# A change to a kernel

A Trainium2 kernel in Tile. Each change is traced through the code before it is run; then its result is given, and at the end why.

## The inputs

From the reference program:

~~~python
D_MODEL = 1024
BATCH = 1
SEQ = 1024
DEPTH = 1
N_SB_HEADS = 8
SB_HEAD_DIM = 64
SB_WIDTH = N_SB_HEADS * SB_HEAD_DIM
POOL_WINDOWS = (2, 4, 8, 16)
N_POOL_GROUPS = len(POOL_WINDOWS)
POOL_GROUP_DIM = 128
POOL_WIDTH = N_POOL_GROUPS * POOL_GROUP_DIM
MIX_WIDTH = SB_WIDTH + POOL_WIDTH
IN_PROJ_WIDTH = 3 * SB_WIDTH + POOL_WIDTH
Q_BLOCK = 128
N_EXPERT_GROUPS = 4
EXPERTS_PER_GROUP = 4
N_EXPERTS = N_EXPERT_GROUPS * EXPERTS_PER_GROUP
TOP_K_IN_GROUP = 2
EXPERT_HIDDEN = 512
DEEPNORM_ALPHA = (2.0 * DEPTH) ** 0.25
DEEPNORM_BETA = (8.0 * DEPTH) ** -0.25
LN_EPS = 1e-5
N_MOD = 6
kernel_name = "hybrid_stickbreak_pool_hmoe_deepnorm_adaln"
_drawn_inputs = setup_inputs
def setup_inputs(seed: int = 0) -> dict:
    key = jax.random.key(seed)
    ks = jax.random.split(key, 20)
    f32 = jnp.float32
    n = lambda k, shape, s: jax.random.normal(k, shape, f32) * s
    d = D_MODEL
    w_in = n(ks[4], (DEPTH, d, IN_PROJ_WIDTH), d ** -0.5)
    v_cols = jnp.zeros((IN_PROJ_WIDTH,), f32).at[2 * SB_WIDTH:3 * SB_WIDTH].set(1.0)
    w_in = w_in * (1.0 + (DEEPNORM_BETA - 1.0) * v_cols)
    return {
        "x": n(ks[0], (BATCH, SEQ, d), 1.0),
        "c": n(ks[1], (BATCH, d), 1.0),
        "w_ada": n(ks[2], (DEPTH, d, N_MOD * d), 0.1 * d ** -0.5),
        "b_ada": n(ks[3], (DEPTH, N_MOD * d), 0.01),
        "w_in": w_in,
        "w_pool": n(ks[5], (DEPTH, N_POOL_GROUPS, POOL_GROUP_DIM, POOL_GROUP_DIM), POOL_GROUP_DIM ** -0.5),
        "pool_scale": 1.0 + n(ks[6], (DEPTH, POOL_WIDTH), 0.05),
        "w_out": n(ks[7], (DEPTH, MIX_WIDTH, d), DEEPNORM_BETA * MIX_WIDTH ** -0.5),
        "ln1_g": 1.0 + n(ks[8], (DEPTH, d), 0.02),
        "ln1_b": n(ks[9], (DEPTH, d), 0.02),
        "w_router_group": n(ks[10], (DEPTH, d, N_EXPERT_GROUPS), d ** -0.5),
        "b_router_group": n(ks[11], (DEPTH, N_EXPERT_GROUPS), 0.01),
        "w_router_expert": n(ks[12], (DEPTH, d, N_EXPERTS), d ** -0.5),
        "b_router_expert": n(ks[13], (DEPTH, N_EXPERTS), 0.01),
        "w_gate": n(ks[14], (DEPTH, N_EXPERTS, d, EXPERT_HIDDEN), d ** -0.5),
        "w_up": n(ks[15], (DEPTH, N_EXPERTS, d, EXPERT_HIDDEN), DEEPNORM_BETA * d ** -0.5),
        "w_down": n(ks[16], (DEPTH, N_EXPERTS, EXPERT_HIDDEN, d), DEEPNORM_BETA * EXPERT_HIDDEN ** -0.5),
        "ln2_g": 1.0 + n(ks[17], (DEPTH, d), 0.02),
        "ln2_b": n(ks[18], (DEPTH, d), 0.02),
    }
def setup_inputs(seed=0):
    import zlib
    import numpy as np
    out = dict(_drawn_inputs(seed))
    spreads = {}
    factors = {'b_ada': 6.167,
     'pool_scale': 3.402,
     'ln1_g': 24.574,
     'ln1_b': 23.372,
     'b_router_group': 200.0,
     'b_router_expert': 200.0,
     'ln2_g': 23.757,
     'ln2_b': 23.998,
     'w_router_expert': 19.226,
     'w_router_group': 6.523,
     'w_gate': 5.814,
     'w_up': 5.431,
     'w_down': 5.434}
    for name, (base, spread) in spreads.items():
        noise = np.random.default_rng([zlib.crc32(name.encode()), seed]).standard_normal(out[name].shape)
        drawn = base * np.exp(spread * noise) if base else spread * noise
        out[name] = __import__('jax').numpy.asarray(drawn.astype(out[name].dtype))
    for name, factor in factors.items():
        out[name] = (out[name] * factor).astype(out[name].dtype)
    return out
~~~

## The kernel

This version passes the check below. Parts that the changes do not touch are left out, as marked.

~~~python
from contextlib import ExitStack
import numpy as np
import concourse.bass as bass
import concourse.tile as tile
from concourse import mybir
from concourse._compat import with_exitstack
F32 = mybir.dt.float32
F32R = mybir.dt.float32r
BF16 = mybir.dt.bfloat16
I32 = mybir.dt.int32
AF = mybir.ActivationFunctionType
OP = mybir.AluOpType
PSUM = bass.MemoryType.PSUM
DRAM = bass.MemoryType.DRAM
P = 128
S = 1024
D = 1024
NT = S // P
KC = D // P
HD = 64
HB = 64
PICK = (mybir.EngineType.Pool, lambda nc: nc.gpsimd)
HALF = (slice(0, HD), slice(HD, P))
TG = 2
NPAIR = 4
ALPHA = 2.0 ** 0.25
EPS = 1e-5
NE = 16
NCH = 24
GRP = 4
NG = NCH // GRP
NOTOK = 4096
NS = 2
ND = NE - NS
L2 = 1
L4 = 2
NB = 2
PY = 1
PT = 0.0
NFILL = 47
NSB = NFILL - 2
XN = "dppdpapp"
ADS = 1
XD = ()
SGD = 0
SGA = 1
# ... lines 47 to 55 stand in the diff
MP_ = 6
TURNS = (0, 13, 1, 12, 2, 11, 3, 10, 4, 9, 5, 8, 6, 7)
LS = 800
BS1 = 14
BR1 = 2
BS2 = 16
BR2 = 2
BATCH = ((1, 0), (3, 2), (5, 4), (6, 6), (7, 7))
ADA = (0, 2, 4, 6, 8, 11, 14, 17, 20)
AB = 6
WB = 3
XA0 = 4
WO = (0, 3, 6, 8)
WOP = (1, 3, 5, 7)
WL = (0, 0)
ULV = ()
XL = ((), (), (4,), (5,), (6,), (), (7,), ())
ADA2 = 4
FILL = (3, "q1", "k1", 2, "q2", "k2", 1, "q3", 0, "k3")
FS = 720
FACT = (1, 3, 4, 5, 6, 7)
FL = 2
UP = tuple(range(8))
DN = tuple(range(7, -1, -1))
ORDERS = (UP, UP, DN, DN)
WINDOWS = (2, 4, 8, 16)
def row_bcast(ap, n, off=0):
    return bass.AP(tensor=ap.tensor, offset=ap.offset + off, ap=[[0, P], [1, n]])
@with_exitstack
def hybrid_layer(ctx: ExitStack, tc: tile.TileContext, x, c, w_ada, b_ada, w_qk, w_v, w_p, w_pool,
                 pool_scale, w_out, ln1_g, ln1_b, w_r, b_r, w_moe, ln2_g, ln2_b, eye, out):
    nc = tc.nc
    consts = ctx.enter_context(tc.tile_pool(name="consts", bufs=1))
    dram = ctx.enter_context(tc.tile_pool(name="dram", bufs=1, space=DRAM))
    pss = ExitStack()
    ps = pss.enter_context(tc.tile_pool(name="ps", bufs=2, space=PSUM))
    ybuf = dram.tile([S, D], F32, name="ybuf")
    u2d = dram.tile([S, D], F32, name="u2d")
    table = dram.tile([P * P, 2], F32, name="table")
    modrow = dram.tile([32, P], F32, name="modrow")
    nc.scalar.preload_act_table_set("sigmoid_and_others")
    diff = consts.tile([P, P], I32, name="diff")
    nc.gpsimd.iota(diff, pattern=[[1, P]], base=0, channel_multiplier=-1)
    ident = consts.tile([P, P], F32, name="ident")
    nc.sync.dma_start(ident, eye)
    tri = consts.tile([P, P], BF16, name="tri")
    nc.vector.tensor_scalar(tri, diff, 0.0, None, op0=OP.is_gt)
    mlim = consts.tile([P, P], F32, name="mlim")
    nc.vector.tensor_scalar(mlim, tri, -0.5, 3.0e38, op0=OP.add, op1=OP.mult)
    zcol = consts.tile([P, 1], F32, name="zcol")
# ... lines 106 to 119 left out
    def after(a, b, c=mybir.DependencyClass.NoSync):
        tc.add_manual_dep(b.ins, a.ins.name, mybir.DependencyInfo(c, mybir.DependencyReason.DATA), reason="order")
    def layer_norm_stats(src, st):
        bn = st.tile([P, 2, 6], F32, name="bn")
        for h in range(2):
            nc.vector.bn_stats(bn[:, h], src[:, h * 512:(h + 1) * 512])
        mv = st.tile([P, 2], F32, name="mv")
        nc.vector.bn_aggr(mv, bn.rearrange("p a b -> p (a b)"))
        rs = st.tile([P, 1], F32, name="rs")
# ... lines 129 to 135 left out
    if True:
# ... lines 137 to 139 left out
        wi = ph.enter_context(tc.tile_pool(name="wi", side="right", bufs=2))
        sgl = [None]
        def load_w(src, raw=None, m="av"):
            raw_first = raw is not None
            if raw is None:
                raw = wi.tile([P, KC, P], F32, name="wraw", bufs=1)
            nc.sync.dma_start(raw, src)
            h = wi.tile([P, KC, P], F32R, name="wh")
            if m[0] == "a":
                ih = nc.scalar.activation(h, raw, AF.Copy)
                if raw_first and SGA:
                    after(sgl[0], ih)
            elif m[0] == "v":
                nc.vector.tensor_copy(h, raw)
            else:
                nc.gpsimd.tensor_copy(h, raw)
            l = wi.tile([P, KC, P], F32R, name="wl")
            (nc.vector if m[1] == "v" else nc.gpsimd).tensor_sub(l, raw, h)
            return h, l
        def evac_q(q):
            return lambda p, cs: nc.scalar.activation(q[:, cs], p, AF.Copy, scale=HD ** -0.5)
        def evac_k(*kk):
            def f(p, cs):
                for k, h, l in zip(kk, HALF, HALF[::-1]):
                    nc.scalar.activation(k[h, cs], p[h], AF.Copy)
# ... lines 165 to 179 left out
        with ExitStack() as p1:
# ... lines 181 to 183 left out
            def v_mm(pv, i, k):
                ts = slice(i * P, (i + 1) * P)
# ... lines 186 to 188 left out
            def half_mm(k, n, zqk, pv):
                cs = slice(n * 512, (n + 1) * 512)
# ... lines 191 to 196 left out
            def modulate(k, n):
                cs = slice(n * 512, (n + 1) * 512)
# ... lines 199 to 202 left out
            def accumulators():
                zqk, zv = ps.tile([P, 1024], F32, name="zz"), ps.tile([P, 1024], F32, name="zz")
                return zqk, [ps.tile([P, 512], F32, name="mm") for _ in range(2)] + [zv[:, :512], zv[:, 512:]]
            xT = mixT
            with ExitStack() as p0:
                adap = p0.enter_context(tc.tile_pool(name="adap", bufs=AB))
                st = p0.enter_context(tc.tile_pool(name="st", bufs=3))
                cc = st.tile([P, KC], F32, name="cc", bufs=1)
                nc.sync.dma_start(cc, c)
                sc = st.tile([P, KC], F32, name="sc", bufs=1)
# ... lines 213 to 216 left out
                pz = ps.tile([P, 1024], F32, name="zz")
                for k in range(KC):
                    nc.tensor.matmul(pz[:, k * P:(k + 1) * P], cb[:, k], ident, start=True, stop=True)
                if SGD:
                    nc.vector.tensor_copy(sg, pz)
                else:
                    sgl[0] = nc.scalar.activation(sg, pz, AF.Copy)
                def x_tile(i):
                    xt = arena[:, i] if i < 4 else adap.tile([P, D], F32, name="wada")
                    nc.sync.dma_start(xt, x[i * P:(i + 1) * P])
                    mean, rs = layer_norm_stats(xt, st)
                    nb = st.tile([P, 1], F32, name="nb")
                    if XN[i] != "a":
                        nc.vector.tensor_scalar(nb, mean, -1.0, None, op0=OP.mult)
                        eng = nc.gpsimd if XN[i] == "p" else nc.vector
                        eng.tensor_scalar(xt, xt, nb, rs, op0=OP.add, op1=OP.mult)
# ... lines 233 to 235 left out
                    for g in range(2):
                        pt = ps.tile([P, 4, P], F32, name="tr")
                        for j in range(4):
                            nc.tensor.transpose(pt[:, j], xt[:, (4 * g + j) * P:(4 * g + j + 1) * P], ident)
                        dst = xT[:, 4 * g:4 * g + 4, i * P:(i + 1) * P]
                        if (i, g) in XD:
                            nc.vector.tensor_copy(dst, pt)
                        else:
                            ev = nc.scalar.activation(dst, pt, AF.Copy)
# ... lines 245 to 257 left out
                for k in range(KC):
# ... lines 259 to 269 left out
                    nc.scalar.activation(wvh[:, k], wvr, AF.Copy)
# ... lines 271 to 279 left out
            def evacuate(n, zqk, pv):
                cs = slice(n * 512, (n + 1) * 512)
                qe(zqk[:, :512], cs)
                ke(zqk[:, 512:], cs)
                for i in range(4):
                    nc.scalar.activation(V[:, :, 4 * n + i], pv[i].rearrange("p (c t) -> p c t", c=NPAIR), AF.Copy)
# ... lines 286 to 303 left out
        for r in range(2):
            q = qsp.tile([P, 4, P], F32R, name=f"qs{r}")
            nc.vector.tensor_copy(q, zcol[:, :, None].to_broadcast([P, 4, P]))
            QS.append(q)
        def s0(cp, i):
            ts = slice(i * P, (i + 1) * P)
            qs = QS[(cp * NT + i) % 2]
            q = Q[cp]
            for hd, r in enumerate(HALF):
                nc.scalar.activation(qs[r, 2 * hd], q[r, ts], AF.Copy)
                nc.vector.tensor_sub(qs[r, 2 * hd + 1], q[r, ts], qs[r, 2 * hd])
                nc.vector.tensor_copy(qs[HALF[1 - hd], 2 * hd], q[r, ts])
        ST = {}
        def s1(cp, i, hd):
# ... lines 318 to 321 left out
            zz = ps.tile([P, 1024], F32, name="zz")[:, a:a + nk]
            m = min(nk, 512 - a)
            for c0, c1 in ((0, m), (m, nk)):
                if c0 < c1:
                    ks = slice(i * P + c0, i * P + c1)
# ... lines 327 to 346 left out
        def s3(cp, i, hd):
            nk = S - i * P
            zz, E, N = ST[cp, i, hd]
            if E is zz:
# ... lines 351 to 358 left out
        def s4(cp, i, hd):
# ... lines 360 to 362 left out
            for g in range(0, nb, 4):
                n = min(4, nb - g)
                AT = ap.tile([P, 4, P], F32, name="AT", bufs=4)
                ATs.append(AT)
                pt = ps.tile([P, 4, P], F32, name="tr")
                for j in range(n):
                    nc.tensor.transpose(pt[:, j], E[:, (g + j) * P:(g + j + 1) * P], ident)
                evn[0] += 1
                if evn[0] % 2 or cp == NPAIR - 1:
                    nc.scalar.activation(AT[:, :n], pt[:, :n], AF.Copy)
                else:
                    nc.vector.tensor_copy(AT[:, :n], pt[:, :n])
# ... lines 375 to 377 left out
            po = ps.tile([P, 512], F32, name="mm")
# ... lines 379 to 384 left out
        def pool_group(g, wf):
# ... lines 386 to 389 left out
            yield from proj_steps(wf, lambda p, cs: nc.scalar.activation(pT[:, cs], p, AF.Copy))
            side.append(pool_tail(g, pT, wpl))
        def pool_tail(g, pT, wpl):
# ... lines 393 to 404 left out
            for a in range(0, S, 512):
                cs = slice(a, a + 512)
# ... lines 407 to 413 left out
            for n in range(2):
                cs = slice(n * 512, (n + 1) * 512)
                pm = ps.tile([P, 512], F32, name="mm")
                nc.tensor.matmul(pm, wpl, sa[:, cs], start=True, stop=True)
                nc.scalar.activation(mixT[:, 4 + g, cs], pm, AF.Copy, scale=pscale[:, g:g + 1])
        side = []
        def proj_steps(wf, evac):
            h, l = wf
            for n in range(2):
                cs = slice(n * 512, (n + 1) * 512)
                po = ps.tile([P, 512], F32, name="mm")
# ... lines 425 to 431 left out
        def fillers():
            seq = FILL
            wn = w_first
            for n, f in enumerate(seq):
# ... lines 436 to 467 left out
        for t in range(nfill):
# ... lines 469 to 471 left out
            if side and next(side[0], side) is side:
                side.pop(0)
            acc += (NT - units[t][1] + 4) / wsum * total
            while done < acc:
                n = next(fill, None)
                if n is None:
# ... lines 478 to 484 left out
        pt = ps.tile([P, 512], F32, name="tr")
        nc.tensor.transpose(pt[:32, :P], mod[:, 16:48], ident)
        rowsb = consts.tile([P, P], F32, name="rowsb")
        nc.scalar.activation(rowsb[:32], pt[:32, :P], AF.Copy)
# ... lines 489 to 492 left out
    XG = [vrow[3], vrow[1], vrow[0]]
# ... lines 494 to 502 left out
    def load_wout(ks):
        for k in ks:
            wt = (vrow[0], vrow[1], sg)[k % 3]
            nc.sync.dma_start(wt, w_out[:, k])
            nc.scalar.activation(woh[:, k], wt, AF.Copy)
# ... lines 508 to 536 left out
    for p, r in enumerate(TURNS):
# ... lines 538 to 546 left out
    for n, i in enumerate(ORDERS[3]):
        nc.gpsimd.iota(pay.bitcast(I32)[:, n, :, 0], pattern=[[0, 2]], base=i * P, channel_multiplier=1)
    slot = rt.tile([P, NT, 2], I32, name="slot")
    mcum = rt.tile([P, NT + 1, 16], BF16, name="mcum")
    nc.vector.memset(mcum[:, 0], 0.0)
    rank_of, cntf = L[0:1, 3, :ND], L[0:1, 4, :NE]
# ... lines 553 to 580 left out
    def affine(xt, nm, rs, g, b, cut, order=lambda *a: None):
        v, p = slice(0, cut), slice(cut, D)
# ... lines 583 to 587 left out
    def wout_pre(n):
        ts = slice(order[n] * P, (order[n] + 1) * P)
        nc.sync.dma_start(XR[n % 3], x[ts])
        for ks in (slice(0, 3), slice(4, 8)):
            split_mix(n, ks)
    def split_mix(n, ks):
        ts = slice(order[n] * P, (order[n] + 1) * P)
        mh = MH[n % 2]
        nc.scalar.activation(mh[:, ks], mixT[:, ks, ts], AF.Copy)
        nc.vector.tensor_sub(ML[n % 2][:, ks], mixT[:, ks, ts], mh[:, ks])
    def wout_mm(n):
        ts = slice(order[n] * P, (order[n] + 1) * P)
        mh, ml, xt = MH[n % 2], ML[n % 2], XR[n % 3]
        split_mix(n, slice(3, 4))
        if n + 1 < NT:
            wout_pre(n + 1)
        else:
            for m in range(2, 6):
                load_group(m)
        hs = p3.tile([P, 2], F32, name="hs", bufs=2)
        ks = (0, 1, 2, 4, 5, 6, 7, 3)
        for h in range(2):
            cs = slice(h * 512, (h + 1) * 512)
            pm = ps.tile([P, 512], F32, name="mm")
# ... lines 612 to 630 left out
        nc.scalar.activation(AX, xt, AF.Copy, scale=ALPHA, accum_out=sx)
# ... lines 632 to 641 left out
    def wout_tail(n):
# ... lines 643 to 645 left out
        for g in range(2):
            if n >= NT - 2:
                pt = ps.tile([P, KC, P], F32, name="zz")[:, :4]
            else:
                pt = ps.tile([P, 4, P], F32, name="tr")
            for j in range(4):
                nc.tensor.transpose(pt[:, j], xt[:, (4 * g + j) * P:(4 * g + j + 1) * P], ident)
            if g and n == NT - 1:
                nc.vector.tensor_copy(uT[:, 4 * g:4 * g + 4], pt)
            else:
                turned[:] = [nc.scalar.activation(uT[:, 4 * g:4 * g + 4], pt, AF.Copy)]
        pr = ps.tile([P, 512], F32, name="tr")
        for k in range(KC):
            q = slice(32 * (k % 4), 32 * (k % 4) + 32)
            nc.tensor.matmul(pr[q, :P], wr[:, k], uT[:, k], start=k < 4, stop=k >= KC - 4)
        nc.scalar.activation(rowsb, pr[:, :P], AF.Copy)
        pr2 = ps.tile([P, 512], F32, name="tr")
        nc.tensor.matmul(pr2[:, :20], rowsb, sel, start=True, stop=True)
        nc.vector.tensor_add(L[:, n], pr2[:, :20], br)
        if n in batches:
            pending.append(route(*batches[n]))
            next(pending[-1])
    def route(j0, j1):
        n = j1 - j0
        last = n == 1
        js = slice(j0, j1)
# ... lines 672 to 689 left out
        for ch, o in enumerate((o1[:, :, 1:], o2)):
# ... lines 691 to 696 left out
        gx, gy, gs, ed = t("gx", 4), t("gy", 4), t("gs"), t("ed")
# ... lines 698 to 702 left out
        nc.vector.tensor_reduce(gs, gx, axis=X, op=OP.add)
        nc.vector.reciprocal(gs, gs)
# ... lines 705 to 708 left out
        for ch, sign in enumerate((-1.0, 1.0)):
            nc.scalar.activation(w[:, :, ch], ed, AF.Sigmoid, scale=sign)
        nc.vector.tensor_mul(w, w, gs[:, :, None].to_broadcast([P, n, 2]))
# ... lines 712 to 717 left out
        pr = ps.tile([P, 512], F32, name="tr")
# ... lines 719 to 736 left out
        for j in range(j0, j1):
            for ch in range(2):
                st = nc.gpsimd.indirect_dma_start(
                    out=table[:], out_offset=bass.IndirectOffsetOnAxis(ap=slot[:, j, ch:ch + 1], axis=0),
                    in_=pay[:, j, ch], in_offset=None)
                for o in scatters:
                    tc.declare_no_dep(st.ins, o.ins, reason="slots are distinct")
                scatters.append(st)
        if j1 == FIRST_PLACED:
            nc.sync.dma_start(T, table[:].rearrange("(p n) c -> p n c", p=P))
            rank_experts(mcum[:, j1])
        yield
    def rank_experts(m):
        pc = ps.tile([P, 512], F32, name="tr")
        nc.tensor.matmul(pc[:, :16], ones, m, start=True, stop=True)
        key = L[0:1, 0, :ND]
        g = p3.tile([P, D], BF16, name="junk").bitcast(F32)[0:1, :ND * ND].rearrange("p (a b) -> p a b", a=ND)
        full = [1, ND, ND]
        nc.vector.scalar_tensor_tensor(key, pc[0:1, NS:16], 16.0, eidx[0:1, NS:], op0=OP.mult, op1=OP.add)
        nc.vector.tensor_tensor(g, key[:, None, :].to_broadcast(full), key[:, :, None].to_broadcast(full), op=OP.is_gt)
        nc.vector.tensor_reduce(rank_of, g, axis=mybir.AxisListType.X, op=OP.add)
    def by_place(out, v, g):
        full = [1, ND, ND]
        yield nc.vector.tensor_tensor(g, turn_of[:, :, None].to_broadcast(full), rank_of[:, None, :].to_broadcast(full),
                                op=OP.is_equal)
        nc.vector.tensor_mul(g, g, v[:, None, :].to_broadcast(full))
        with nc.allow_low_precision(reason="small integers"):
            nc.vector.tensor_reduce(out, g, axis=mybir.AxisListType.X, op=OP.add)
    placed = []
    def place(pr, junk, MP, M, i):
        t = lambda name, *sh, dt=F32: p3.tile([P, *sh], dt, name=name)
        X = mybir.AxisListType.X
        rank, row, blk, bo = t("rank", 2, dt=I32), t("row", 2, dt=I32), t("blk", 2, dt=I32), t("bo", 2, NT)
        nc.vector.tensor_mul(M, M, pr[:, None, :16].to_broadcast([P, 2, 16]))
        with nc.allow_low_precision(reason="ranks are small integers"):
            nc.vector.tensor_reduce(rank, M, axis=X, op=OP.add)
        nc.vector.tensor_scalar(row, rank, P - 1, None, op0=OP.bitwise_and)
        nc.vector.tensor_scalar(blk, rank, 7, None, op0=OP.logical_shift_right)
        nc.vector.tensor_tensor(bo, row_i[:, None, :NT].to_broadcast([P, 2, NT]),
                                blk[:, :, None].to_broadcast([P, 2, NT]), op=OP.is_equal)
        if not placed:
            placed.append(ps.tile([P, 512], F32, name="mm")[:, :2 * P].rearrange("p (s c) -> p s c", c=2))
        acc = placed[0]
        B = junk[:, P:3 * P].rearrange("p (b c) -> p b c", b=NT)
        hots = ((rowsb, t("hot", NT, 32)), (junk[:, :P], B))
        for ch, (A, B) in enumerate(hots):
            full = [P, NT, 32]
            nc.vector.tensor_tensor(A, row_i, row[:, ch:ch + 1].to_broadcast([P, P]), op=OP.is_equal)
            nc.vector.tensor_mul(B, bo[:, ch, :, None].to_broadcast(full),
                                 MP[:, ch].rearrange("p e c -> p (e c)")[:, None, :].to_broadcast(full))
            nc.tensor.matmul(acc.rearrange("p s c -> p (s c)"), A, B.rearrange("p b c -> p (b c)"),
                             start=ch == 0 and i == FIRST_PLACED, stop=ch == 1 and i == NT - 1)
        if i < NT - 1:
# ... lines 790 to 796 stand in the diff
        e, g = divmod(m, NG)
        gs = slice(g * GRP, (g + 1) * GRP)
        if e < NS:
            return nc.sync.dma_start(RAW[m % NL], w_moe[e, :, gs])
        r = nc.values_load(perm[0:1, e - NS:e - NS + 1], engines=[mybir.EngineType.SP], min_val=0, max_val=NE - 1)
        return nc.sync.dma_start(RAW[m % NL], w_moe[bass.ds(r, 1), :, gs].rearrange("o p c n -> (o p) c n"))
    FIRST_PLACED = min(a for n, a in BATCH if n == a)
    batches = {}
    for n, a in BATCH:
        batches[n] = (a, n + 1)
    queue = []
    def advance_queue(n):
        while n > 0 and queue:
            if next(queue[0], queue) is queue:
                queue.pop(0)
            n -= 1
    pending = []
    def push(n):
        def gen():
            for i, _ in enumerate(wout_mm(n)):
                if i == RB and pending:
                    next(pending.pop(0))
                if n == NT - 1 and i == TB:
                    wout_tail(n - 1)
                yield
            if 1 <= n < NT - 1 or TB > 3:
                wout_tail(n - 1)
            yield 1
        queue.append(gen())
    pushed = 0
    for t in range(nfill, len(units) + L4):
        step(t)
        if t - nfill + 1 < len(WO):
            load_wout(range(WO[t - nfill], WO[t - nfill + 1]))
        if t == 6 * NT - 1 + L4:
            wout_pre(0)
        if t - L4 >= 3 * 2 * NT and units[t - L4][2] == 1:
            push(pushed)
            pushed += 1
        if queue:
            advance_queue(4)
    for m in range(2):
        load_group(m)
    advance_queue(1000)
    wos.close()
    attn.close()
    low.close()
    moe = ExitStack()
    ring = moe.enter_context(tc.tile_pool(name="ring", bufs=1))
    RAW += [ring.tile([P, GRP, 512], F32, name=f"raw{i}") for i in range(len(RAW), NL)]
    LR = [ring.tile([P, GRP, 512], F32R, name=f"LR{i}") for i in range(NH)]
    HR = [ring.tile([P, GRP, 512], F32R, name=f"HR{i}") for i in range(NH)]
    XA = [[ring.tile([P, KC, P], F32R, name=f"xa{a}{i}") for i in range(2)] for a in range(2)]
    for m in range(6, NL):
        load_group(m)
    nc.gpsimd.memset(XG[0], 0.0)
    while pending:
        next(pending.pop(0))
    wout_tail(NT - 1)
    ready = next(pending.pop(0))
    pc = ps.tile([P, 512], F32, name="tr")
    nc.tensor.matmul(pc[:, :16], ones, mcum[:, NT], start=True, stop=True)
    nc.vector.tensor_copy(cntf, pc[0:1, :16])
    cnt = consts.tile([1, 16], I32, name="cnt")
    nc.vector.tensor_copy(cnt, pc[0:1, :16])
    cntmax = consts.tile([1, 1], I32, name="cntmax")
    nc.vector.tensor_reduce(cntmax, pc[0:1, :16], axis=mybir.AxisListType.X, op=OP.max)
    nblk = consts.tile([1, 16], I32, name="nblk")
    nc.vector.tensor_scalar(nblk, cnt, P - 1, None, op0=OP.add)
    nc.vector.tensor_scalar(nblk, nblk, 7, None, op0=OP.logical_shift_right)
    p3s.close()
# ... lines 868 to 893 stand in the diff
        if e < NS:
            return Ti[:n, b * 16 + e, 0:1], T[:n, b * 16 + e, 1:2]
        return TP.bitcast(I32)[:n, b, e - NS, 0:1], TP[:n, b, e - NS, 1:2]
    def pick(e):
        r = nc.values_load(perm[0:1, e - NS:e - NS + 1], engines=[PICK[0]], min_val=0, max_val=NE - 1)
        src = Ti.rearrange("p (b e) c -> p b e c", e=16)[:, 0:2, bass.ds(r, 1)]
        PICK[1](nc).tensor_copy(TP.bitcast(I32)[:, :, e - NS:e - NS + 1], src)
    def gather(e, b, rows=P):
        return nc.gpsimd.indirect_dma_start(
# ... lines 903 to 927 stand in the diff
        return t
    def behind(k, ins):
        if k in newest:
            after(newest[k], ins)
    stores = []
    def fin_stats(i, y):
        if i in FACT:
            nm, var = mod[:, i:i + 1], mod[:, 8 + i:9 + i]
            junk = act.tile([P, D], F32, name="y", bufs=1)
            behind("a", nc.scalar.activation(junk, y, AF.Copy, scale=-1.0 / D, accum_out=nm))
            behind("a", nc.scalar.activation(junk, y, AF.Square, bias=nm, accum_out=var))
            return nm, var
        bn = act.tile([P, 2, 6], F32, name="bn")
        for h in range(2):
            behind("d", nc.vector.bn_stats(bn[:, h], y[:, h * 512:(h + 1) * 512]))
        mv = mod[:, 32 + 2 * i:34 + 2 * i]
        nc.vector.bn_aggr(mv, bn.rearrange("p a b -> p (a b)"))
        return mv[:, 0:1], mv[:, 1:2]
    def fin_rs(i, nm, var):
        rs, nb = mod[:, 16 + i:17 + i], mod[:, 24 + i:25 + i]
        if i in FACT:
            nc.gpsimd.tensor_scalar(rs, var, 1.0 / D, EPS, op0=OP.mult, op1=OP.add)
        else:
            nc.gpsimd.tensor_scalar(rs, var, EPS, None, op0=OP.add)
            nc.gpsimd.tensor_scalar(nm, nm, -1.0, None, op0=OP.mult)
        nc.gpsimd.tensor_tensor(rs, rs, nhalf, op=OP.pow)
        nc.gpsimd.tensor_tensor(nb, nm, rs, op=OP.mult)
        return nm, rs, nb
    def fin_out(i, y, nm, rs, nb):
        v, p = slice(0, FS), slice(FS, D)
        behind("d", nc.vector.scalar_tensor_tensor(y[:, v], y[:, v], nm, gb[:, 0, v], op0=OP.add, op1=OP.mult))
        nc.vector.scalar_tensor_tensor(y[:, v], y[:, v], rs, gb[:, 1, v], op0=OP.mult, op1=OP.add)
        behind("a", nc.scalar.activation(y[:, p], y[:, p], AF.Identity, bias=nb, scale=rs))
# ... lines 961 to 967 stand in the diff
        for i in range(NT + FL):
            if i < NT:
                st.append(fin_stats(i, ys[i]))
                yield
            if i >= FL:
                fin_out(i - FL, ys[i - FL], *st[i - FL])
                yield
            if i < NT:
                st[i] = fin_rs(i, *st[i])
    sent = [[]]
    def expert(e, n_e):
# ... lines 979 to 1007 stand in the diff
        def rest(t):
            if not last:
                return
            if t == 0:
                nc.sync.dma_start(gb[:, 0], row_bcast(ln2_g, D))
                nc.sync.dma_start(gb[:, 1], row_bcast(ln2_b, D))
                for i in range(NT):
                    whole_of_ybuf(nc.sync.dma_start(YT[i], ybuf[i * P:(i + 1) * P]))
            if t == 1:
                for b in range(2):
                    whole_of_ybuf(nc.gpsimd.indirect_dma_start(
                        out=XG[2 if b else e % 2][:cnts[b]], out_offset=None, in_=ybuf[:],
                        in_offset=bass.IndirectOffsetOnAxis(ap=slots(e, b, cnts[b])[0], axis=0),
                        bounds_check=S - 1, oob_is_err=False))
        bulk, ticks = iter(final(YT)), [0]
        def tick():
            ticks[0] += 1
# ... lines 1025 to 1046 stand in the diff
            note("d", nc.vector.tensor_mul(s[:, :256], s[:, :256], pg[:, 256:]))
            return s
        def turn(b, s):
            n = cnts[b]
# ... lines 1051 to 1078 stand in the diff
            ys_[b] = ytail if b else act.tile([P, D], F32, name="y", bufs=1)
        def finish(b):
            n = cnts[b]
            y = ys_[b]
            yb = XG[2 if b else e % 2][:n]
            gate = slots(e, b, n)[1]
            bn = act.tile([P, 4, 6], F32, name="bn4")[:n]
            for (dh, cs), py in zip(parts[b], pys[b]):
                ys = slice(dh * 512 + cs.start, dh * 512 + cs.stop)
                if n == HB:
                    nc.scalar.activation(y[:n, ys], py[HB:], AF.Copy, scale=gate)
                    nc.vector.scalar_tensor_tensor(y[:n, ys], py[:HB], gate, y[:n, ys], op0=OP.mult, op1=OP.add)
                    nc.vector.tensor_mul(y[:n, ys], y[:n, ys], g2row[:n, ys])
                else:
                    nc.vector.scalar_tensor_tensor(y[:n, ys], py[:, cs], gate, g2row[:n, ys], op0=OP.mult, op1=OP.mult)
                nc.vector.tensor_add(y[:n, ys], y[:n, ys], yb[:, ys])
                for q in range(ys.start, ys.stop, 256):
                    nc.vector.bn_stats(bn[:, q // 256], y[:n, q:q + 256])
            mv = act.tile([P, 2], F32, name="mv")[:n]
            nc.vector.bn_aggr(mv, bn.rearrange("p a b -> p (a b)"))
            nc.vector.tensor_scalar(mv[:, 0:1], mv[:, 0:1], -1.0, None, op0=OP.mult)
            nc.vector.tensor_scalar(mv[:, 1:2], mv[:, 1:2], EPS, None, op0=OP.add)
            nc.gpsimd.tensor_tensor(mv[:, 1:2], mv[:, 1:2], nhalf[:n], op=OP.pow)
            affine(y[:n], mv[:, 0:1], mv[:, 1:2], gb[:n, 0], gb[:n, 1], LS)
        def emit(b):
            if last:
                return finish(b)
            n = cnts[b]
            y = ys_[b]
            gate = slots(e, b, n)[1]
            for (dh, cs), py in zip(parts[b], pys[b]):
                ys = slice(dh * 512 + cs.start, dh * 512 + cs.stop)
                if n == HB:
                    nc.scalar.activation(y[:n, ys], py[HB:], AF.Copy, scale=gate)
                    nc.vector.scalar_tensor_tensor(y[:n, ys], py[:HB], gate, y[:n, ys], op0=OP.mult, op1=OP.add)
                    nc.vector.tensor_mul(y[:n, ys], y[:n, ys], g2row[:n, ys])
                else:
                    nc.vector.scalar_tensor_tensor(y[:n, ys], py[:, cs], gate, g2row[:n, ys], op0=OP.mult, op1=OP.mult)
        def send(b):
            n = cnts[b]
            sc = nc.gpsimd.indirect_dma_start(
                out=out if last else ybuf[:], out_offset=bass.IndirectOffsetOnAxis(ap=slots(e, b, n)[0], axis=0),
                in_=ys_[b][:n], in_offset=None, bounds_check=S - 1, oob_is_err=False,
                **({} if last else dict(compute_op=OP.add)))
            for o in stores if last else ():
                after(o, sc, mybir.DependencyClass.Sync)
            for o in sent[-1]:
                after(o, sc, mybir.DependencyClass.Sync)
            for o in prev:
# ... lines 1128 to 1156 stand in the diff
            pass
        emit(0)
        send(0)
        with tc.If(n_e > P):
            down(1, 0)
# ... lines 1162 to 1182 stand in the diff
        src = cnt[0:1, e:e + 1] if e < NS else cntp[0:1, e - NS:e - NS + 1]
        n_e = nc.values_load(src, min_val=0, max_val=S)
        if e == 0:
            scratch = act.tile([P, D], F32, name="y", bufs=1)[0:1, :2 * ND * ND].rearrange("p (r a b) -> p r a b", r=2, a=ND)
            for r, (o, v) in enumerate(((perm, eidx[0:1, NS:]), (cntp, cntf[:, NS:]))):
                calc = by_place(o, v, scratch[:, r])
                after(ready, next(calc))
                next(calc, None)
        expert(e, n_e)
    def overflow(e, b, done=None):
        idx = act.tile([P, 1], I32, name="oidx", bufs=1)
        gate = act.tile([P, 1], F32, name="ogate", bufs=1)
        col = bass.ds(b * 16 + e, 1)
        nc.vector.tensor_copy(idx, Ti[:, col, 0])
        nc.vector.tensor_copy(gate, T[:, col, 1])
        if done is not None:
            nc.vector.memset(idx[done], NOTOK)
        xo = XG[0]
        nc.gpsimd.indirect_dma_start(out=xo, out_offset=None, in_=u2d[:],
                                     in_offset=bass.IndirectOffsetOnAxis(ap=idx[:, 0:1], axis=0),
                                     bounds_check=S - 1, oob_is_err=False)
        for g in range(NG):
            nc.sync.dma_start(RAW[g], w_moe[bass.ds(e, 1), :, g * GRP:(g + 1) * GRP].rearrange("o p c n -> (o p) c n"))
        xf = XG[2].rearrange("p (k t) -> p k t", t=P)
        for g in range(2):
            pt = ps.tile([P, 4, P], F32, name="tr")
            for j in range(4):
                nc.tensor.transpose(pt[:, j], xo[:, (4 * g + j) * P:(4 * g + j + 1) * P], ident)
            nc.scalar.activation(xf[:, 4 * g:4 * g + 4], pt, AF.Copy)
        hT = XG[1][:, :512].rearrange("p (f t) -> p f t", t=P)
        for half in range(2):
            pg = ps.tile([P, 512], F32, name="mm", bufs=6)
            for k in range(KC):
                nc.tensor.matmul(pg, xf[:, k], RAW[2 * half + k // GRP][:, k % GRP], start=k == 0, stop=k == KC - 1)
            sg_ = act.tile([P, 256], F32, name="silu")
            nc.scalar.activation(sg_, pg[:, :256], AF.Silu)
            nc.vector.tensor_mul(sg_, sg_, pg[:, 256:])
            pt = ps.tile([P, 2, P], F32, name="tr")
            for j in range(2):
                nc.tensor.transpose(pt[:, j], sg_[:, j * P:(j + 1) * P], ident)
            nc.scalar.activation(hT[:, 2 * half:2 * half + 2], pt, AF.Copy)
        y = act.tile([P, D], F32, name="y", bufs=1)
        for dh in range(2):
            cs = slice(dh * 512, (dh + 1) * 512)
            py = ps.tile([P, 512], F32, name="mm", bufs=6)
            for f in range(4):
                nc.tensor.matmul(py, hT[:, f], RAW[4 + f // 2][:, 2 * (f % 2) + dh], start=f == 0, stop=f == 3)
            nc.vector.scalar_tensor_tensor(y[:, cs], py, gate, g2row[:, cs], op0=OP.mult, op1=OP.mult)
        nc.gpsimd.indirect_dma_start(out=ybuf[:], out_offset=bass.IndirectOffsetOnAxis(ap=idx[:, 0:1], axis=0),
                                     in_=y, in_offset=None, bounds_check=S - 1, oob_is_err=False,
                                     compute_op=OP.add)
    top = nc.values_load(cntmax[0:1, 0:1], min_val=0, max_val=S)
    with tc.If(top > P + HB):
        with tc.For_i(0, NE, 1) as e:
# ... lines 1237 to 1240 left out
            with tc.If(n_e > P + HB):
                overflow(e, 1, slice(0, HB))
        newest.clear()
        e = nc.values_load(perm[0:1, ND - 1:ND], min_val=0, max_val=NE - 1)
        overflow(e, 0)
        overflow(e, 1, slice(HB, P))
        for i in range(NT):
            nc.sync.dma_start(YT[i], ybuf[i * P:(i + 1) * P])
        for _ in final(YT):
            pass
    moe.close()
def layouts(inp):
# ... lines 1253 to 1273 left out
    wg, wu = (np.asarray(inp[n])[0].reshape(NE, KC, P, 2, 256) for n in ("w_gate", "w_up"))
    wd = np.asarray(inp["w_down"])[0].reshape(NE, 4, P, 2, 512)
    w_moe = np.empty((NE, P, NCH, 512), np.float32)
    gu = w_moe[:, :, :16].reshape(NE, P, 2, KC, 2, 256)
    gu[:, :, :, :, 0] = wg.transpose(0, 2, 3, 1, 4)
    gu[:, :, :, :, 1] = wu.transpose(0, 2, 3, 1, 4)
    w_moe[:, :, 16:] = wd.transpose(0, 2, 1, 3, 4).reshape(NE, P, 8, 512)
# ... lines 1281 to 1285 left out
def kernel(**inputs):
# ... lines 1287 to 1291 left out
    for name in _INS:
        a = lay[name]
        arrays[f"in_{name}_dram"] = a
        args.append(nc.dram_tensor(f"in_{name}_dram", a.shape, mybir.dt.from_np(a.dtype), kind="ExternalInput").ap())
    args.append(nc.dram_tensor("out_0_dram", (S, D), F32, kind="ExternalOutput").ap())
# ... lines 1297 to 1300 left out
~~~

## The check

Each version is built for the chip and then run in the instruction-level simulator with its race detector on. The run must end, and the outputs must be finite and agree with the reference within bounds. A version can fail by a data race, a semaphore race, a deadlock, NaN or inf, wrong values, a read of memory that it has not written, or a refusal by the build. The simulator fills memory that was never written with NaN and refuses most reads of bytes that still belong to an earlier tile. Tile gives a tile its slot at its first write; tiles of one tag take their slots in the order in which the code first writes them, while other ready work may be reordered; a deadlock over slots is found when the kernel is built.

## Change 1, to the kernel above

~~~diff
--- before.py
+++ after.py
@@ -47,9 +47,7 @@
 WS = "vvvv"
 PRE = 0
 SPLIT = 800
-EARLY = -1
-AHEAD = 3
-K0 = 1
+NSP = 4
 RB = 0
 TB = 1
 MT = 2
@@ -790,7 +788,7 @@
             return
         nc.vector.tensor_add(T[:, :, 1], T[:, :, 1], acc[:, :, 1])
         return nc.vector.tensor_tensor(Ti[:, :, 0], acc[:, :, 0], Ti[:, :, 0], op=OP.add)
-    NL, NH = 9, 4
+    NL, NH = 11, 3
     RAW = [arena[:, 2 * a:2 * a + 2].rearrange("p a (c n) -> p (a c) n", n=512) for a in range(2)]
     RAW += [mixT[:, 2 * a:2 * a + 2].rearrange("p a (c n) -> p (a c) n", n=512) for a in range(4)]
     def load_group(m):
@@ -868,26 +866,24 @@
     pss.close()
     ps = ctx.enter_context(tc.tile_pool(name="ps2", bufs=2, space=PSUM))
     act = moe.enter_context(tc.tile_pool(name="act", bufs=2))
-    xb_h = act.tile([P, KC, P], F32R, name="xb_h", bufs=1)
-    xb_l = act.tile([P, KC, P], F32R, name="xb_l", bufs=1)
+    xb = act.tile([P, KC, HB], F32, name="xb", bufs=1)
     g2row = sg
     nc.sync.dma_start(g2row, G2R)
-    gb = RAW[6].rearrange("p (r a) n -> p r (a n)", r=2)
+    gb = RAW[8].rearrange("p (r a) n -> p r (a n)", r=2)
     newest = {}
     def note(k, ins):
         newest[k] = ins
         return ins
-    def split_group(m):
-        r, l, h = RAW[m % NL], LR[m % NH], HR[m % NH]
+    def split_group(s):
+        m = NG * (s // NSP) + s % NSP
+        r, l, h = RAW[m % NL], LR[s % NH], HR[s % NH]
         for a in range(2):
             cs = slice(2 * a, 2 * a + 2)
             rnd = note("a", nc.scalar.activation(h[:, cs], r[:, cs], AF.Copy))
-            if m == 0:
+            if s == 0:
                 after(turned[0], rnd)
-            eng = nc.gpsimd if a and m % 2 or m <= EARLY else nc.vector
-            sub = eng.tensor_sub(l[:, cs], r[:, cs], h[:, cs])
-            note("d" if eng is nc.vector else "p", sub)
-            if EARLY < m < AHEAD:
+            sub = note("d", nc.vector.tensor_sub(l[:, cs], r[:, cs], h[:, cs]))
+            if s < NH:
                 after(ready, sub)
     TP = act.tile([P, 2, ND, 2], F32, name="TP", bufs=1)
     def slots(e, b, n):
@@ -903,25 +899,21 @@
             out=XG[2 if b else e % 2][:rows], out_offset=None, in_=u2d[:],
             in_offset=bass.IndirectOffsetOnAxis(ap=slots(e, b, rows)[0], axis=0),
             bounds_check=S - 1, oob_is_err=False)
-    def prep(e, b):
-        h, l = XA[e % 2] if b == 0 else (xb_h, xb_l)
-        src = XG[2 if b else e % 2]
+    def prep(e):
+        h, l = XA[e % 2]
         for g in range(2):
             pt = ps.tile([P, 4, P], F32, name="tr")
             for j in range(4):
-                nc.tensor.transpose(pt[:, j], src[:, (4 * g + j) * P:(4 * g + j + 1) * P], ident)
+                nc.tensor.transpose(pt[:, j], XG[e % 2][:, (4 * g + j) * P:(4 * g + j + 1) * P], ident)
             gs = slice(4 * g, 4 * g + 4)
             note("a", nc.scalar.activation(h[:, gs], pt, AF.Copy))
             note("d", nc.vector.tensor_sub(l[:, gs], pt, h[:, gs]))
     def prep_tail():
-        for g in range(TG):
-            n = KC // TG
-            gs = slice(n * g, n * g + n)
-            pt = ps.tile([P, n, HB], F32, name="tr")
-            for k in range(n):
-                nc.tensor.transpose(pt[:, k], XG[2][:HB, (n * g + k) * P:(n * g + k + 1) * P], ident[:HB, :HB])
-            note("a", nc.scalar.activation(xb_h[:, gs, :HB], pt, AF.Copy))
-            note("d", nc.vector.tensor_sub(xb_h[:, gs, HB:], pt, xb_h[:, gs, :HB]))
+        for g in range(2):
+            pt = ps.tile([P, 4, HB], F32, name="tr")
+            for j in range(4):
+                nc.tensor.transpose(pt[:, j], XG[2][:HB, (4 * g + j) * P:(4 * g + j + 1) * P], ident[:HB, :HB])
+            note("a", nc.scalar.activation(xb[:, 4 * g:4 * g + 4], pt, AF.Copy))
     def fold(t, src):
         nc.scalar.activation(t, src[HB:], AF.Copy)
         nc.vector.tensor_add(t, t, src[:HB])
@@ -961,7 +953,7 @@
         nc.gpsimd.tensor_mul(y[:, p], y[:, p], gb[:, 0, p])
         nc.gpsimd.tensor_add(y[:, p], y[:, p], gb[:, 1, p])
         stores.append(nc.sync.dma_start(out[i * P:(i + 1) * P], y))
-    YT = [RAW[7 + a].rearrange("p (r a) n -> p r (a n)", r=2)[:, r] for a in range(2) for r in range(2)]
+    YT = [RAW[9 + a].rearrange("p (r a) n -> p r (a n)", r=2)[:, r] for a in range(2) for r in range(2)]
     YT += [arena[:, r] for r in range(4)]
     def final(ys):
         st = []
@@ -979,29 +971,25 @@
         newest.clear()
         stores.clear()
         last = e == NE - 1
-        if e == 0:
-            for m in range(NL + K0, NL + AHEAD):
-                load_group(m)
-        else:
-            advance(NG * e + 2)
         gather(e, 1, HB)
         if not last:
             gather(e + 1, 0)
         if e + NS < NE:
             pick(e + NS)
         cnts = (P, HB)
-        split = [XA[e % 2], (xb_h, xb_l)]
+        xa_h, xa_l = XA[e % 2]
         hts = [[], []]
-        def mm3(o, b, xs, j, w, st, sp, cs=slice(0, 512)):
-            if b == 0:
-                tick()
-            h, l = w[0][:, j[1], cs], w[1][:, j[1], cs]
-            nc.tensor.matmul(o, xs[0][:, j[0]], h, start=st, stop=False)
-            if cnts[b] == HB:
-                nc.tensor.matmul(o, xs[0][:, j[0]], l, start=False, stop=sp)
-            else:
-                nc.tensor.matmul(o, xs[0][:, j[0]], l, start=False, stop=False)
-                nc.tensor.matmul(o, xs[1][:, j[0]], h, start=False, stop=sp)
+        def raw(g, j):
+            return RAW[(NG * e + g) % NL][:, j]
+        def mm_split(o, k, s, j):
+            tick()
+            h, l = HR[s % NH][:, j], LR[s % NH][:, j]
+            nc.tensor.matmul(o, xa_h[:, k], h, start=k == 0, stop=False)
+            nc.tensor.matmul(o, xa_h[:, k], l, start=False, stop=False)
+            nc.tensor.matmul(o, xa_l[:, k], h, start=False, stop=k == KC - 1)
+        def mm_pair(o, x, w, k, n):
+            q = HALF[k % 2]
+            nc.tensor.matmul(o[q], x, w, start=k < 2, stop=k >= n - 2)
         def whole_of_ybuf(ins):
             for o in sent[-1]:
                 after(o, ins, mybir.DependencyClass.Sync)
@@ -1025,22 +1013,24 @@
             n = ticks[0] - BS1
             if last and n >= 0 and n % BR1 == 0:
                 next(bulk, None)
-        def gate_up(b, half, mid=None):
+        def gate_up(half, mid=None):
             pg = ps.tile([P, 512], F32, name="mm", bufs=6)
-            for gg in range(2):
-                m = NG * e + 2 * half + gg
-                w = HR[m % NH], LR[m % NH]
-                for j in range(4):
-                    k = 4 * gg + j
-                    mm3(pg, b, split[b], (k, j), w, k == 0, k == KC - 1)
-                    if mid and k in mid:
-                        mid[k]()
-                if b == 0 and half == 0 and gg == 0:
-                    advance(NG * e + 3)
+            for k in range(KC):
+                s = NSP * e + 2 * half + k // GRP
+                mm_split(pg, k, s, k % GRP)
+                if mid and k in mid:
+                    mid[k]()
+                if k % GRP == GRP - 1 and s + NH < NE * NSP:
+                    split_group(s + NH)
+            return pg
+        def gate_up_tail(half):
+            pg = ps.tile([P, 512], F32, name="mm", bufs=6)
+            for k in range(KC):
+                mm_pair(pg, xb[:, k], raw(2 * half + k // GRP, k % GRP), k, KC)
             return pg
         def gated(b, pg):
             n = cnts[b]
-            s = act.tile([P, 512], F32, name="silu")[:n]
+            s = act.tile([P, 512], F32, name="silut" if b else "silu")[:n]
             if n == HB:
                 pg = fold(s, pg)
             note("a", nc.scalar.activation(s[:, :256], pg[:, :256], AF.Silu))
@@ -1051,28 +1041,23 @@
             pt = ps.tile([P, 2, P], F32, name="tr")
             for j in range(2):
                 nc.tensor.transpose(pt[:, j, :n], s[:, j * P:(j + 1) * P], ident[:n, :n])
-            hh = act.tile([P, 2, P], F32R, name="hh", bufs=4)
-            note("a", nc.scalar.activation(hh[:, :, :n], pt[:, :, :n], AF.Copy))
-            if n == HB:
-                hl = None
-                note("d", nc.vector.tensor_sub(hh[:, :, n:], pt[:, :, :n], hh[:, :, :n]))
-            else:
-                hl = act.tile([P, 2, P], F32R, name="hl")
-                note("d", nc.vector.tensor_sub(hl, pt, hh))
-            hts[b].append((hh, hl))
+            hh = act.tile([P, 2, P], F32, name="hh", bufs=4)[:, :, :n]
+            note("a", nc.scalar.activation(hh, pt[:, :, :n], AF.Copy))
+            hts[b].append(hh)
         pys = [[], []]
         whole = slice(0, 512)
-        parts = [((0, whole), (1, slice(0, 256)), (1, slice(256, 512))), ((0, whole), (1, whole))]
-        terms = [(((0,), (1,)), ((0,), (1,)), ((), (0, 1))), (((0,), (1,)), ((0,), (1,)))]
-        def down(b, gg):
-            for n, (dh, cs) in enumerate(parts[b]):
-                for g in terms[b][n][gg]:
-                    if g == 0:
-                        pys[b].append(ps.tile([P, 512], F32, name="mm", bufs=6))
-                    w = HR[(NG * e + 4 + g) % NH], LR[(NG * e + 4 + g) % NH]
-                    for f in range(2):
-                        mm3(pys[b][n][:, cs], b, hts[b][g], (f, 2 * f + dh), w, g == 0 and f == 0,
-                            g == 1 and f == 1, cs)
+        parts = [((0, whole), (1, whole))] * 2
+        def down(b, g):
+            for dh in range(2):
+                if g == 0:
+                    pys[b].append(ps.tile([P, 512], F32, name="mm", bufs=6))
+                for f in range(2):
+                    k, w = 2 * g + f, raw(4 + g, 2 * f + dh)
+                    if b:
+                        mm_pair(pys[b][dh], hts[b][g][:, f], w, k, 4)
+                    else:
+                        tick()
+                        nc.tensor.matmul(pys[b][dh], hts[b][g][:, f], w, start=k == 0, stop=k == 3)
         prev = []
         ys_ = {}
         def new_y(b):
@@ -1128,29 +1113,26 @@
                 tc.declare_no_dep(sc.ins, o.ins, reason="tokens of one expert are distinct")
             prev.append(sc)
         rest(0)
-        pa0 = gate_up(0, 0)
+        pa0 = gate_up(0)
         a0 = gated(0, pa0)
         rest(1)
-        pa1 = gate_up(0, 1, {MT: lambda: turn(0, a0)})
+        pa1 = gate_up(1, {MT: lambda: turn(0, a0)})
+        a1 = gated(0, pa1)
         with tc.If(n_e > P):
             prep_tail()
-            pb0 = gate_up(1, 0)
+            pb0 = gate_up_tail(0)
             b0 = gated(1, pb0)
-            pb1 = gate_up(1, 1)
+            pb1 = gate_up_tail(1)
             turn(1, b0)
             b1 = gated(1, pb1)
             turn(1, b1)
         newest.clear()
-        advance(NG * e + 4)
-        advance(NG * e + 5)
-        a1 = gated(0, pa1)
+        refill(range(NG * e, NG * e + 4))
         if not last:
-            prep(e + 1, 0)
+            prep(e + 1)
         turn(0, a1)
         down(0, 0)
-        advance(NG * e + 6)
         down(0, 1)
-        advance(NG * e + 7)
         new_y(1)
         new_y(0)
         for _ in bulk if last else ():
@@ -1162,21 +1144,19 @@
             down(1, 1)
             emit(1)
         newest.clear()
+        refill(range(NG * e + 4, NG * e + 6))
         send(1)
         sent.append(prev)
-    def advance(m):
-        if m < NE * NG:
-            split_group(m)
-        if m + NL < NE * NG:
-            load_group(m + NL)
+    def refill(ms):
+        for m in ms:
+            if m + NL < NE * NG:
+                load_group(m + NL)
     g0 = gather(0, 0)
     for a in (1, 2):
         nc.gpsimd.memset(XG[a], 0.0)
-    for m in range(AHEAD):
-        split_group(m)
-    for m in range(NL, NL + K0):
-        load_group(m)
-    prep(0, 0)
+    for s in range(NH):
+        split_group(s)
+    prep(0)
     ytail = act.tile([P, D], F32, name="ytail", bufs=1)
     nc.gpsimd.memset(ytail, 0.0)
     for e in range(NE):
~~~

### Trace

1. Hunks in order.
- Constants: `EARLY`, `AHEAD`, `K0` go and `NSP = 4` arrives.
- `NL, NH = 11, 3`: ring tiles RAW, LR and HR.
- The act pool loses `xb_h`/`xb_l` and gains `xb` (F32, [P, 8, 64]); `gb` moves to RAW[8]; `split_group` is indexed by s.
- `prep` drops b, and `prep_tail` writes plain F32.
- YT moves to RAW[9] and RAW[10] plus arena.
- `expert`: new `raw`, `mm_split`, `mm_pair`, `gate_up`, `gate_up_tail`; tag "silut"; `hh` becomes F32 and `hl` goes; `parts` gets two entries per b; `down` reads RAW.
- The order around the two Ifs changes, and `refill` replaces `advance`.

2. Space. RAW ring tiles go from indices 6..8 (3) to 6..10 (5), at 8 KiB per partition each: +16 KiB. LR and HR go from 4+4 to 3+3: −16 KiB. The ring is therefore unchanged. In act, `xb_h`/`xb_l` at 4 KiB each leave and `xb` at 2 KiB comes; `hl` at 2 × 1 KiB leaves and "silut" at 2 × 2 KiB comes. The net is −8 + 2 − 2 + 4 = −4 KiB, so no growth.

3. Is every RAW group loaded before it is read? Groups 0..5 come from `load_group` in the push phase, and 6..10 from `for m in range(6, NL)`. Expert e issues `refill(range(NG * e, NG * e + 4))` and `refill(range(NG * e + 4, NG * e + 6))`, that is, loads 6e+11..6e+16. Before expert e the loads therefore reach 6(e−1)+16 = 6e+10.
- e = 0: splits 0..2 come first, then `split_group(s + NH)` for s+NH = 3..6. By `m = NG * (s // NSP) + s % NSP` these are m = 3, 6, 7, 8, all loaded.
- e = 7: s = 28..31 gives splits 31..34, m = 45, 48, 49, 50; loads reach 52.
- e = 15: s = 60 gives split 63 (m = 93); the later ones stop at `s + NH < NE * NSP`. Loads stop at group 95.
The largest m in any trip is 6e+8, below 6e+10.

4. Do the refills overwrite data still to be read? Slot m % 11 of groups 6e..6e+3 is read by the splits and, in the first If, by `raw(2 * half + k // GRP, ...)`. The refill is written after that If. Groups 6e+4 and 6e+5 are read by `down(0, ·)` and by `down(1, ·)` in the second If; their refill follows it. All are tile accesses, which Tile orders as write after read. Closed by the position of the two `refill` lines.

5. Is `perm` read before it is written? `load_group` reads perm only for e ≥ 2, that is, m ≥ 12. The pre-loop loads end at 10. Group 12 is loaded inside expert 0, after the `by_place` code that fills perm when `e == 0`.

6. HR/LR reuse: s = 0 is read at k = 0..3, then `split_group(3)` writes slot 0. s = 3 is needed at half 1, k = 4..7, after s = 1 and s = 2. The split waits on matmuls earlier in TensorE's order and no earlier matmul waits on it, so there is no cycle. Each matmul reads slot s % 3, the one its split wrote.

7. The last expert's reuse. Groups 90..95 sit in slots 2..7. `rest(0)` writes gb (slot 8), YT 0..3 (slots 9, 10) and arena (slots 0, 1). Those slots held 85..89, expert 14's groups, with readers earlier in the code. No load follows them: m + 11 < 96 ends at m = 84, which goes to slot 7. `overflow` writes RAW[0..5] only, so gb in RAW[8] survives for the final pass, and YT is reloaded there.

8. `mm_pair` accumulation. `o[q]` alternates partitions 0..63 and 64..127 of one bank, with `start=k < 2`. Does the second start clear the first group's bits? The Trainium skill's PSUM page makes a zero region the bank times the written quadrants; 64 columns from partition 0 cover quadrants 0 and 1, and from 64 quadrants 2 and 3. The regions are disjoint. For n = 8, k = 0, 1 start and k = 6, 7 stop; in `down(1, ·)`, k = 0, 1 start at g = 0 and k = 2, 3 stop at g = 1, for each dh. Both halves are written in full, and `fold`, like the HB branch of `emit`, adds py[HB:] to py[:HB], which is even-k plus odd-k terms: the wanted sum.

9. Operand legality. `xb[:, k]` is [128, 64] F32 against RAW [128, 512], one bank of output. Are the RAW views F32? `overflow` already multiplies F32 `xf` and `hT` by RAW[0..5], and the ring tiles are F32. The start partition 64 is a legal column tile by the skill's TensorE page. `hh` is F32 and all of `[:, :, :n]` is written before `hts[b][g][:, f]` reads it. The K order matches: hidden block 2g+f against `raw(4 + g, 2 * f + dh)`, as in `overflow`.

10. Slots. "mm" has 6: pa0, pa1, pb0, pb1, two py, two py. pa0 is freed by `gated(0, pa0)`, pa1 now before the first If, and pb0/pb1 inside it, so the four py tiles fit. "tr" has 2, and each is evacuated at once. "silu" holds a0 and a1; a0 is freed at MT = 2, and a1 is held across the If until `turn(0, a1)`. The tail uses "silut", so it cannot wait on a1. That separation is needed. "hh" has 4 slots for a0, b0, b1, a1, all read before expert e+1's counterparts.

11. `rest(1)` of the last expert gathers ybuf into XG[2] before `prep_tail` reads XG[2] in the If. That would give the tail wrong inputs if the last expert exceeds 128 tokens. Did the change create it? Both the call order and the source tile are the same in the removed lines, so the change does not alter that path. The last expert comes from the ranked `perm`; its count cannot be formed from the printed lines.

12. Dependencies. `newest` is cleared after each If; inside the Ifs only `note` runs and `tick` does not, since `mm_pair` has no tick. `after(ready, sub)` for s < 3 covers the same three splits as before, now all on VectorE. The last expert's ticks are 16 + 8 = 24, so bulk steps at 14, 16, ..., 24, and `for _ in bulk` drains the rest before `emit(0)`. The "y" junk tile is first written ahead of the output y, so the single slot frees in order.

13. `finish(0)` with two 512-wide parts fills bn indices 0..3 through `range(ys.start, ys.stop, 256)`. No printed line still uses `AHEAD`, `K0`, `EARLY`, `advance` or `mm3`; left-out lines cannot be checked.

14. Weighing. No fault was met on the printed lines. The riskiest new access is the direct matmul read of RAW against its refill, closed by the two `refill` calls placed after each If. Next is the paired accumulation, closed by disjoint quadrants. The residual doubt is step 11's unchanged path and the unseen lines. The forecast is a pass.

Verdict before the run: it passes the check (chance of passing: 82 in 100).

### Result

The version passed the check. It also gave the right result on a Trainium2 chip.

## Why change 1 passed

A near version deadlocked:

~~~text
DeadlockException: Deadlock detected!
Tile silu_4929 (needed by I-4907, BassTileConditionalBlock from kernel.py::1121) is waiting for a slot of tag 'silu' (without tag= or offset=, a tile's tag is its name) of pool 'act' (bufs=2); only 1 of that tag's slots is held (by silu_4904), but this control-flow block can't start until as many are free as its body uses.
If the tiles on a line above must be live at the same time, raise bufs= for their tag or give some of them another tag.
  line 1277, in kernel: with tile.TileContext(nc) as tc:
~~~

From that version to this one:

~~~diff
--- before.py
+++ after.py
@@ -1031,5 +1031,5 @@
         def gated(b, pg):
             n = cnts[b]
-            s = act.tile([P, 512], F32, name="silu")[:n]
+            s = act.tile([P, 512], F32, name="silut" if b else "silu")[:n]
             if n == HB:
                 pg = fold(s, pg)
~~~

The easiest place to break was the tag "silu" of pool `act`, which has two slots. The change moves `a1 = gated(0, pa1)` ahead of `with tc.If(n_e > P):`, while `turn(0, a1)`, which releases it, stays after the block. One slot is therefore held across the whole block. Inside, `b0` and `b1` both come from `gated`. The line `name="silut" if b else "silu"` gives them a tag of their own, so the block asks for no "silu" slot at all.

The near version differs in that line alone: `b0` and `b1` were "silu" too. Its message says that one slot is held, by `silu_4904` (likely `a1`), and that the block "can't start until as many are free as its body uses". Two tiles in the body against one free slot is a cycle, because the release stands behind the block. The message supplies this rule. That `turn(1, b0)` comes before `b1` is made does not help, since the count is taken when the block starts.

In the kernel before the change one tag sufficed, because `a1 = gated(0, pa1)` stood after the block and `a0` was already released by the `turn` at `MT`.

The trace in hindsight. The forecast was right. Step 10 decided it: it saw `a1` "held across the If" and that "the tail uses "silut"", and called the separation needed. It did not state that the near version's block needs as many "silu" slots free at entry as its body uses; the message adds that. Recounted: −4 KiB in act, 0 in the ring, loads up to 6e+10 against reads up to 6e+8, 24 ticks, final groups in slots 2..7.

Step 11's doubt, `rest(1)` overwriting XG[2] before `prep_tail`, stands in the passing version and in the kernel before it. A last expert with more than 128 tokens is not shown to have been run. Step 9's F32 type for RAW rested on `overflow`, as the arena's declaration is left out; the build accepted it.

To carry over. When a change moves the making of a tile ahead of a conditional block and leaves its release behind it, count for that tag the slots held at entry plus the slots that the tiles made in the body use, and compare the sum with `bufs`. Here the two tail tiles used two slots; a body may make more tiles than `bufs`, as this block does with its four "tr" tiles on two slots, when none of that tag has to be held across it.
